# A change to a kernel

A Trainium2 kernel in Tile. Each change is traced through the code before it is run; then its result is given, and at the end why.

## The inputs

From the reference program:

~~~python
D_MODEL = 1024
BATCH = 1
SEQ = 1024
DEPTH = 2
HEAD_DIM = 64
A_Q_HEADS = 8
A_KV_HEADS = 2
WINDOW = 128
ROPE_DIM = HEAD_DIM // 4
ROPE_THETA = 500000.0
B_HEADS = 4
B_DK = 64
B_DV = 64
C_HEADS = 4
C_DK = 64
C_DV = 64
CONV_WIDTH = 4
CHUNK = 64
D_FF = -(-8 * D_MODEL // (3 * 256)) * 256
D_MIX = A_Q_HEADS * HEAD_DIM + B_HEADS * B_DV + C_HEADS * C_DV
C_CONV_CH = C_HEADS * (2 * C_DK + C_DV)
IN_SIZES = (A_Q_HEADS * HEAD_DIM, A_KV_HEADS * HEAD_DIM, A_KV_HEADS * HEAD_DIM,
            B_HEADS * B_DK, B_HEADS * B_DK, B_HEADS * B_DV, B_HEADS * B_DV,
            C_CONV_CH, C_HEADS * C_DV, C_HEADS, C_HEADS)
D_IN = sum(IN_SIZES)
NORM_EPS = 1e-6
kernel_name = 'hybrid_swa_hgrn2_gdn_block'
_drawn_inputs = setup_inputs
def setup_inputs(seed: int = 0) -> dict:
    key = jax.random.key(seed)
    ks = jax.random.split(key, 24)
    f32 = jnp.float32
    def nrm(k, shape, scale):
        return jax.random.normal(k, shape, f32) * scale
    x = nrm(ks[0], (BATCH, SEQ, D_MODEL), 1.0)
    c = nrm(ks[1], (BATCH, D_MODEL), 1.0)
    positions = jnp.broadcast_to(jnp.arange(SEQ, dtype=jnp.int32)[None, :], (BATCH, SEQ))
    ada_w = nrm(ks[2], (DEPTH, D_MODEL, 6 * D_MODEL), 0.5 * D_MODEL ** -0.5)
    ada_b = nrm(ks[3], (DEPTH, 6 * D_MODEL), 0.02)
    norm_mix = 1.0 + nrm(ks[4], (DEPTH, D_MODEL), 0.05)
    w_in = nrm(ks[5], (DEPTH, D_MODEL, D_IN), D_MODEL ** -0.5)
    attn_q_norm = 1.0 + nrm(ks[6], (DEPTH, HEAD_DIM), 0.05)
    attn_k_norm = 1.0 + nrm(ks[7], (DEPTH, HEAD_DIM), 0.05)
    attn_sinks = nrm(ks[8], (DEPTH, A_Q_HEADS), 1.0)
    hgrn_lb_logits = nrm(ks[9], (DEPTH, B_HEADS * B_DK), 1.0)
    hgrn_out_norm = 1.0 + nrm(ks[10], (DEPTH, B_DV), 0.05)
    gdn_conv_w = nrm(ks[11], (DEPTH, CONV_WIDTH, C_CONV_CH), CONV_WIDTH ** -0.5)
    gdn_a_log = jnp.log(jax.random.uniform(ks[12], (DEPTH, C_HEADS), f32, 1.0, 16.0))
    dt = jnp.exp(jax.random.uniform(ks[13], (DEPTH, C_HEADS), f32, math.log(1e-3), math.log(1e-1)))
    gdn_dt_bias = dt + jnp.log(-jnp.expm1(-dt))
    gdn_out_norm = 1.0 + nrm(ks[14], (DEPTH, C_DV), 0.05)
    w_out = nrm(ks[15], (DEPTH, D_MIX, D_MODEL), D_MIX ** -0.5)
    norm_ffn = 1.0 + nrm(ks[16], (DEPTH, D_MODEL), 0.05)
    w_gate = nrm(ks[17], (DEPTH, D_MODEL, D_FF), D_MODEL ** -0.5)
    w_up = nrm(ks[18], (DEPTH, D_MODEL, D_FF), D_MODEL ** -0.5)
    w_down = nrm(ks[19], (DEPTH, D_FF, D_MODEL), D_FF ** -0.5)
    return {'x': x, 'c': c, 'positions': positions, 'ada_w': ada_w, 'ada_b': ada_b,
            'norm_mix': norm_mix, 'w_in': w_in, 'attn_q_norm': attn_q_norm,
            'attn_k_norm': attn_k_norm, 'attn_sinks': attn_sinks, 'hgrn_lb_logits': hgrn_lb_logits,
            'hgrn_out_norm': hgrn_out_norm, 'gdn_conv_w': gdn_conv_w, 'gdn_a_log': gdn_a_log,
            'gdn_dt_bias': gdn_dt_bias, 'gdn_out_norm': gdn_out_norm, 'w_out': w_out,
            'norm_ffn': norm_ffn, 'w_gate': w_gate, 'w_up': w_up, 'w_down': w_down}
def setup_inputs(seed=0):
    import zlib
    import numpy as np
    out = dict(_drawn_inputs(seed))
    spreads = {}
    factors = {'norm_mix': 2.692,
     'attn_q_norm': 8.0,
     'attn_k_norm': 8.0,
     'attn_sinks': 64.0,
     'hgrn_out_norm': 6.624,
     'gdn_out_norm': 8.0,
     'norm_ffn': 2.793}
    for name, (base, spread) in spreads.items():
        noise = np.random.default_rng([zlib.crc32(name.encode()), seed]).standard_normal(out[name].shape)
        drawn = base * np.exp(spread * noise) if base else spread * noise
        out[name] = __import__('jax').numpy.asarray(drawn.astype(out[name].dtype))
    for name, factor in factors.items():
        out[name] = (out[name] * factor).astype(out[name].dtype)
    return out
~~~

## The kernel

This version passes the check below. Parts that the changes do not touch are left out, as marked.

~~~python
import math
from contextlib import ExitStack
import concourse.bass as bass
import concourse.tile as tile
from concourse import mybir
from concourse._compat import with_exitstack
from concourse.masks import make_identity
F32 = mybir.dt.float32
F32R = mybir.dt.float32r
I32 = mybir.dt.int32
U8 = mybir.dt.uint8
AF = mybir.ActivationFunctionType
ALU = mybir.AluOpType
AX = mybir.AxisListType
PSUM = bass.MemoryType.PSUM
DRAM = bass.MemoryType.DRAM
D = 1024
S = 1024
DEPTH = 2
DFF = 2816
HT = 512
NB = 4
EPS = 1e-6
INV_FREQ = [1.0, 0.1939227432012558, 0.03760603070259094, 0.007292664609849453,
            0.0014142135623842478, 0.00027424818836152554, 5.3182957344688475e-05,
            1.0313385246263351e-05]
LEVELS = [32, 16, 8, 4, 2, 1]
HALVES = [64] + LEVELS
NL = len(HALVES)
LN_FLOOR = 60
LN_FLOOR_LN = 60 * math.log(2.0)
C_AQ, C_AK, C_CB, C_KK, C_LF, C_BV, C_BG, C_CG = 0, 512, 768, 776, 1032, 1288, 1544, 1800
TMW = 2056
N_A, N_B, N_C = 54, 40, 82
W_AQ, W_AK, W_BQ, W_BF, W_BV, W_BG, W_CQ, W_CG, W_CB = 0, 512, 768, 1024, 1280, 1536, 1792, 2560, 2816
def bc(ap, shape):
    return ap.broadcast_to(tuple(shape))
class K:
    pass
def rsqrt(k, out, in_, n, scale, eps):
    V = k.nc.vector
    sm = k.small
    v = sm.tile([128, 16], F32, name="rs_v", tag="rs")[:, :n]
    y = sm.tile([128, 16], F32, name="rs_y", tag="rs")[:, :n]
    t = sm.tile([128, 16], F32, name="rs_t", tag="rs")[:, :n]
# ... lines 46 to 53 left out
def build_consts(k, positions):
    nc, tc = k.nc, k.tc
    cp = k.const
    G, V = nc.gpsimd, nc.vector
    t1 = k.mp.tile([128, 1024], F32, name="h_ld")
    t2 = k.mp.tile([128, 6, 128], F32, name="cv").rearrange("p a t -> p (a t)")
# ... lines 60 to 68 left out
    k.identr = cp.tile([128, 128], F32R, name="identr")
    V.tensor_copy(k.identr, idt)
    k.ident = k.identr.bitcast(F32)
    k.ones = cp.tile([128, 128], F32, name="ones")
    G.memset(k.ones, 1.0)
    yield
    def sel(ap, pattern, base, cm):
        G.affine_select(out=ap, in_=ap, pattern=pattern, compare_op=ALU.is_ge, fill=0.0,
                        base=base, channel_multiplier=cm)
    G.memset(mc, 1.0)
# ... lines 79 to 86 left out
    k.mc = cp.tile([128, NL + 1, 128], F32R, name="mcr")
    V.tensor_copy(k.mc, mc)
    k.tri = cp.tile([128, 128], F32, name="tri")
    V.tensor_copy(k.tri, mc[:, NL, :])
    G.memset(k.tri[0:64, 64:128], 0.0)
    k.lmask = cp.tile([128, 7, 64], U8, name="lmask")
    k.lmask0 = cp.tile([128, 64], F32, name="lmask0")
# ... lines 94 to 107 left out
    k.cst = cp.tile([128, 128], F32R, name="cst")
    k.cst2 = cp.tile([128, 128], F32R, name="cst2")
# ... lines 110 to 114 left out
    k.incl = cp.tile([128, 64], F32, name="incl")
    k.nstrict = cp.tile([128, 64], F32, name="nstrict")
# ... lines 117 to 125 left out
    k.amask = cp.tile([128, 128], U8, name="amask")
# ... lines 127 to 129 left out
    k.cm = cp.tile([128, 2], F32, name="cm")
# ... lines 131 to 133 left out
    k.ma1 = cp.tile([128, 1], F32, name="ma1")
# ... lines 135 to 141 left out
    k.delta = cp.tile([128, 4, 32], F32, name="delta")
# ... lines 143 to 153 left out
    rem = 2 * math.pi
    parts = []
    for _ in range(4):
        e2 = math.floor(math.log2(rem)) - 7
        v = math.floor(rem / 2.0 ** e2) * 2.0 ** e2
        parts.append(v)
        rem -= v
    parts.append(rem)
    for v in parts:
        V.scalar_tensor_tensor(out=ang, in0=nn, scalar=-v, in1=ang, op0=ALU.mult, op1=ALU.add)
    lim = float.fromhex("0x1.921fb4p+1")
    V.tensor_scalar(out=ang, in0=ang, scalar1=lim, scalar2=-lim, op0=ALU.min, op1=ALU.max)
    k.sin2 = cp.tile([128, 8, 2, 8], F32, name="sin2")
    k.cos2 = cp.tile([128, 8, 2, 8], F32, name="cos2")
# ... lines 168 to 173 left out
    k.kring = cp.tile([128, 4, 2, 128], F32R, name="kring")
    k.vring = cp.tile([128, 2, 128], F32, name="vring")
    k.sB = cp.tile([128, 2, 128], F32, name="sB")
    k.sC = cp.tile([128, 2, 128], F32, name="sC")
def layer_consts(k, l, w):
    nc = k.nc
    V = nc.vector
    lp = k.lconst
    c = K()
    row = lambda ap, n: bass.AP(tensor=ap.tensor, offset=ap.offset, ap=[[0, 128], [1, n]])
    c.gq = lp.tile([128, 2, 64], F32, name="gq")
    nc.sync.dma_start(out=c.gq[:, 0, :], in_=row(w["attn_q_norm"][l], 64))
    nc.sync.dma_start(out=c.gq[:, 1, :], in_=row(w["attn_k_norm"][l], 64))
    c.sink = lp.tile([128, 8], F32, name="sink")
    nc.sync.dma_start(out=c.sink, in_=row(w["attn_sinks"][l], 8))
    c.gbc = lp.tile([128, 2, 64], F32, name="gbc")
# ... lines 190 to 192 left out
    c.nega = lp.tile([128, 4], F32, name="nega")
# ... lines 194 to 196 left out
    c.dt = lp.tile([128, 4], F32, name="dt")
    nc.sync.dma_start(out=c.dt, in_=row(w["gdn_dt_bias"][l], 4))
    c.cw = lp.tile([128, 6, 4], F32, name="cw")
    nc.sync.dma_start(out=c.cw, in_=w["gdn_conv_w"][l])
    c.lb = c.k1 = None
    if l > 0:
        c.lb = lp.tile([128, 256], F32, name="lb")
        c.k1 = lp.tile([128, 256], F32, name="k1")
# ... lines 205 to 208 left out
        V.tensor_tensor(out=mx, in0=e[:, 0, :], in1=e[:, 1, :], op=ALU.max)
        V.tensor_tensor(out=e, in0=e, in1=bc(mx[:, None, :], (128, DEPTH, 256)), op=ALU.subtract)
        nc.scalar.activation(e, e, AF.Exp)
        V.tensor_tensor(out=mx, in0=e[:, 0, :], in1=e[:, 1, :], op=ALU.add)
        V.reciprocal(mx, mx)
        V.tensor_tensor(out=e, in0=e, in1=bc(mx[:, None, :], (128, DEPTH, 256)), op=ALU.mult)
        V.tensor_tensor(out=c.lb, in0=e[:, 0, :], in1=e[:, 1, :], op=ALU.add)
        V.tensor_tensor(out=c.lb, in0=c.lb, in1=e[:, 0, :], op=ALU.subtract)
        V.tensor_scalar(out=c.k1, in0=c.lb, scalar1=-1.0, scalar2=1.0, op0=ALU.mult, op1=ALU.add)
    return c
def attention(k, lc, h, src, r2):
    nc, tc = k.nc, k.tc
    V, A, G, T = nc.vector, nc.scalar, nc.gpsimd, nc.tensor
# ... lines 222 to 224 left out
    qs = mp.tile([128, 4, 2, 64], F32R, name="a_qs")
    qT = mp.tile([128, 4, 128], F32R, name="a_qT")
    ks = mp.tile([128, 2, 2, 2, 64], F32R, name="a_ks")
# ... lines 228 to 231 left out
    sq = mp.tile([128, 10, 64], F32, name="a_sq")
    def load(b):
        at = r2[:, 2560 + 768 * (b % 2):3328 + 768 * (b % 2)]
        nc.sync.dma_start(out=at, in_=tmr[b, :, 0:768])
        return at
    nxt = load(0)
    yield 3.0
    for b in range(NB):
# ... lines 240 to 248 left out
        ss = k.small.tile([128, 10], F32, name="a_ss")
        V.tensor_reduce(out=ss, in_=sq, op=ALU.add, axis=AX.X)
        rs = k.small.tile([128, 10], F32, name="a_rs")
        rsqrt(k, rs, ss, 10, 1.0 / 64, EPS)
        rq = k.small.tile([128, 8], F32, name="a_rq")
# ... lines 254 to 266 left out
        V.tensor_tensor(out=ps_, in0=xr, in1=s16, op=ALU.mult)
        V.tensor_tensor(out=qk[:, :, 0:8], in0=pc[:, :, 0:8], in1=ps_[:, :, 8:16], op=ALU.subtract)
        V.tensor_tensor(out=qk[:, :, 8:16], in0=pc[:, :, 8:16], in1=ps_[:, :, 0:8], op=ALU.add)
        yield 4.0
        A.activation(ks[:, :, 0], bc(qk[:, 8:10, None, :], (128, 2, 2, 64)), AF.Copy)
        for u in range(2):
            V.tensor_tensor(out=ks[:, :, 1, u, :], in0=qk[:, 8:10, :],
                            in1=ks[:, :, 0, u, :].bitcast(F32), op=ALU.subtract)
        def split_q(g):
            A.activation(qs[:, :, 0, :], qk[:, 4 * g:4 * g + 4, :], AF.Copy)
            V.tensor_tensor(out=qs[:, :, 1, :], in0=qk[:, 4 * g:4 * g + 4, :],
                            in1=qs[:, :, 0, :].bitcast(F32), op=ALU.subtract)
        split_q(0)
        yield 2.0
        pk = k.pb.tile([128, 4, 128], F32R, name="pk", tag="b")
# ... lines 282 to 284 left out
        den = k.small.tile([128, 8], F32, name="a_den")
        yield 0.5
        po = k.pb.tile([128, 4, 128], F32, name="po", tag="b")
        for g in range(2):
            pq = k.pb.tile([128, 4, 128], F32R, name="pq", tag="b")
# ... lines 290 to 297 left out
            for j0 in range(0, 4, 2):
                psc = k.pb.tile([128, 2, 2, 128], F32, name="psc", tag="b")
                for jj in range(2):
                    j = j0 + jj
                    for i in range(2):
# ... lines 303 to 305 left out
                        else:
                            T.matmul(psc[:, jj].rearrange("p a b -> p (a b)"), qT[:, j, :],
                                     k.kring[:, 2 * g + i].rearrange("p a b -> p (a b)"),
                                     start=(i == 0), stop=(i == 1))
                if not first:
                    A.activation(sc[:, j0:j0 + 2, :], psc[:, :, 1 - cur, :], AF.Copy)
                V.copy_predicated(sc[:, j0:j0 + 2, :], bc(k.amask[:, None, :], (128, 2, 128)), psc[:, :, cur, :])
            yield 1.5
            mx = k.small.tile([128, 4], F32, name="a_mx")
# ... lines 315 to 317 left out
            nm = k.small.tile([128, 4], F32, name="a_nm")
# ... lines 319 to 323 left out
            es_ = k.small.tile([128, 4], F32, name="a_es")
# ... lines 325 to 331 left out
            pt = k.pb.tile([128, 4, 128], F32, name="pt", tag="b")
# ... lines 333 to 335 left out
            G.affine_select(out=ptc, in_=ptc, pattern=[[0, 4], [1, 128]],
                            compare_op=ALU.is_ge, fill=0.0, base=0, channel_multiplier=-1)
            if not first:
                A.activation(ptp, pt, AF.Copy)
                G.affine_select(out=ptp, in_=ptp, pattern=[[0, 4], [-1, 128]],
# ... lines 341 to 343 left out
            T.matmul(og, k.vring[:, cur, 64 * g:64 * g + 64], ptc.rearrange("p a b -> p (a b)"),
                     start=True, stop=first)
            if not first:
                T.matmul(og, k.vring[:, 1 - cur, 64 * g:64 * g + 64],
                         ptp.rearrange("p a b -> p (a b)"), start=False, stop=True)
            if g == 0:
                yield 0.0
        ot = mp.tile([128, 4, 128], F32, name="a_ot", tag="fo")
# ... lines 352 to 354 left out
class Finish:
    def __init__(self, k, mixr, gate, t0, b, pt, junk, swapped=False):
        self.k, self.mixr, self.t0, self.b, self.pt, self.junk, self.swapped = k, mixr, t0, b, pt, junk, swapped
        self.g4 = gate.rearrange("p (h d) -> p h d", d=64)
        self.sq = k.mp.tile([128, 4, 64], F32, name="f_sq", tag="f1")
        self.ss = k.small.tile([128, 4], F32, name="f_ss")
    def part(self, po, rows=slice(0, 128)):
        nc = self.k.nc
        p4 = po.rearrange("p (h d) -> p h d", d=64)
        for j in range(4):
            nc.scalar.activation(self.junk[rows, j, :], p4[:, j, :], AF.Square, accum_out=self.ss[rows, j:j + 1])
        nc.vector.tensor_tensor(out=self.sq[rows], in0=p4, in1=self.g4[rows], op=ALU.mult)
    def rest(self):
        k = self.k
        nc = k.nc
        r = k.small.tile([128, 4], F32, name="f_r")
        rsqrt(k, r, self.ss, 4, 1.0 / 64, EPS)
        nc.vector.tensor_tensor(out=self.sq, in0=self.sq, in1=bc(r[:, :, None], (128, 4, 64)), op=ALU.mult)
        yield 6.0
        pt = self.pt()
        for p in range(2):
            nc.tensor.transpose(pt[:, p, :], self.sq[:, 2 * p:2 * p + 2, :].rearrange("p a b -> p (a b)"), k.ident)
        ot = k.mp.tile([128, 4, 128], F32, name="f_ot", tag="fo")
        if self.swapped:
# ... lines 379 to 384 left out
def hgrn(k, lc, l, h, src, r2):
    nc, tc = k.nc, k.tc
    V, A, G, T = nc.vector, nc.scalar, nc.gpsimd, nc.tensor
    tmr = src.tm.rearrange("(b p) c -> p b c", p=128)
    mixr = src.mix.rearrange("(a p) t -> p a t", p=128)
    E = r2[:, 0:2048].rearrange("p (a l t) -> p a l t", a=2, l=NL + 1)
# ... lines 391 to 397 left out
    ld = mp.tile([128, 1024], F32, name="h_ld")
    kk, lf, vv, gate = (ld[:, 256 * i:256 * i + 256] for i in range(4))
    def load(b):
        nc.sync.dma_start(out=ld[:, 0:512], in_=tmr[:, b, C_KK:C_KK + 512])
    load(0)
    yield 3.0
    for b in range(NB):
        nc.sync.dma_start(out=ld[:, 512:1024], in_=tmr[:, b, C_BV:C_BV + 512])
        nc.sync.dma_start(out=qT, in_=src.bq.rearrange("(a p) t -> p a t", p=128)[:, :, 128 * b:128 * b + 128])
        lfh = mp.tile([128, 256], F32R, name="h_lfh")
        A.activation(lfh, lf, AF.Copy)
        lfl = mp.tile([128, 256], F32R, name="h_lfl")
        V.tensor_tensor(out=lfl, in0=lf, in1=lfh.bitcast(F32), op=ALU.subtract)
        yield 1.5
        pk = k.pb.tile([128, 2, 128], F32, name="hpk", tag="b")
# ... lines 413 to 415 left out
        for p in range(2):
            for hf in range(2):
                pd = k.pb.tile([128, 512], F32, name="pd", tag="b")
# ... lines 419 to 423 left out
        pe = k.pb.tile([128, 256], F32, name="pe", tag="b")
# ... lines 425 to 438 left out
        for lv in ((0, 1, 2, 3), (4, 5, 6)):
            pl = [k.pb.tile([128, 4, 2, 64], F32, name=f"pl{r}", tag="b") for r in range(2)]
# ... lines 441 to 466 left out
        po = k.pb.tile([128, 256], F32, name="hpo", tag="b")
        pu = k.pb.tile([128, 2, 128], F32, name="hpu", tag="b")
# ... lines 469 to 488 left out
        fin = Finish(k, mixr, gate, 4, b, lambda: k.pb.tile([128, 2, 128], F32, name="hf_pt", tag="b"),
# ... lines 490 to 492 left out
def gdn(k, lc, h, src, r4):
    nc, tc = k.nc, k.tc
    V, A, G, T = nc.vector, nc.scalar, nc.gpsimd, nc.tensor
    tmr = src.tm.rearrange("(b p) c -> p b c", p=128)
    mixr = src.mix.rearrange("(a p) t -> p a t", p=128)
    TT = r4[0][:, 0:512].rearrange("p (h t) -> p h t", h=4)
    CT = r4[0][:, 512:1024].rearrange("p (h t) -> p h t", h=4)
    AD = r4[1].rearrange("p (j c) -> p j c", c=32)
# ... lines 501 to 504 left out
    L = r4[3][:, 768:1024].rearrange("p (h d) -> p h d", h=4)
    RR = k.mp.tile([128, 2, 4, 64], F32, name="g_RR")
# ... lines 507 to 511 left out
    def load(b):
        cv = mp.tile([128, 6, 128], F32, name="cv")
        nc.sync.dma_start(out=cv, in_=src.cv.rearrange("(a p) t -> p a t", p=128)[:, :, 128 * b:128 * b + 128])
        return cv
    cb = mp.tile([128, NB, 8], F32, name="cb")
    nc.sync.dma_start(out=cb, in_=tmr[:, :, C_CB:C_CB + 8])
    be = mp.tile([128, NB, 4], F32, name="be")
    bh = mp.tile([128, NB, 4], F32, name="bh")
    gg = mp.tile([128, NB, 4], F32, name="gg")
    t1 = mp.tile([128, NB, 4], F32, name="gt1")
# ... lines 522 to 532 left out
    gm = mp.tile([128, NB, 2, 4], F32, name="gm")
# ... lines 534 to 537 left out
    pg = k.pc.tile([128, 64], F32, name="pg", tag="c")
# ... lines 539 to 542 left out
    eg = mp.tile([128, 2, NB, 4], F32, name="eg")
    A.activation(eg.rearrange("p a b h -> p (a b h)"), pg[:, 0:32], AF.Exp)
    gl = mp.tile([128, NB, 2, 2], F32, name="gl")
# ... lines 546 to 548 left out
    ggh = mp.tile([128, NB, 4], F32R, name="ggh")
    V.tensor_copy(ggh, gg)
    ggl = mp.tile([128, NB, 4], F32R, name="ggl")
    V.tensor_tensor(out=ggl, in0=gg, in1=ggh.bitcast(F32), op=ALU.subtract)
    yield 1.0
    hm = lambda hh: (hh % 2) * 2 + hh // 2
    fl = lambda ap: ap.rearrange("p a b -> p (a b)")
    for b in range(NB):
        for c in range(2):
            nc.sync.dma_start(out=gate[64 - 64 * c:128 - 64 * c, :], in_=tmr[64 * c:64 * c + 64, b, C_CG:C_CG + 256])
        pa = k.pc.tile([128, 2, 4, 64], F32, name="pa", tag="c")
        pv = k.pc.tile([128, 4, 64], F32, name="pv", tag="c")
# ... lines 561 to 566 left out
        sq = mp.tile([128, 8, 64], F32, name="g_sq", tag="g2")
        ss = k.small.tile([128, 8], F32, name="g_ss")
# ... lines 569 to 571 left out
        rr = k.small.tile([128, 8], F32, name="g_rr")
# ... lines 573 to 581 left out
        kd = mp.tile([128, 4, 64], F32, name="g_kd")
        G.tensor_tensor(out=kd, in0=kn, in1=bc(eg[:, 1, b, :, None], (128, 4, 64)), op=ALU.mult)
        qd = mp.tile([128, 4, 64], F32, name="g_qd")
        V.tensor_tensor(out=qd, in0=qn, in1=bc(eg[:, 0, b, :, None], (128, 4, 64)), op=ALU.mult)
        grs = []
        for nm, gs in (("grh", ggh), ("grl", ggl)):
            gr = mp.tile([128, 4, 64], F32R, name=nm)
# ... lines 589 to 594 left out
        p1 = k.pc.tile([128, 4, 128], F32, name="g_p1", tag="c")
        p2 = k.pc.tile([128, 2, 128], F32, name="g_p2", tag="c")
# ... lines 597 to 605 left out
        pd = k.pc.tile([128, 4, 64], F32, name="g_pd", tag="c")
# ... lines 607 to 609 left out
        Li = mp.tile([128, 4, 64], F32, name="g_Li", tag="g1b")
# ... lines 611 to 613 left out
        pkk = [k.pc.tile([128, 2, 128], F32, name=f"pkk{r}", tag="c") for r in range(2)]
# ... lines 615 to 620 left out
        AT = mp.tile([128, 4, 64], F32, name="g_AT", tag="g1")
        qkT = mp.tile([128, 2, 2, 64], F32, name="g_qkT")
# ... lines 623 to 625 left out
        at_d = mp.tile([128, 4, 32], F32, name="at_d")
# ... lines 627 to 632 left out
        U = mp.tile([128, 4, 32], F32, name="g_U")
        G.tensor_copy(U, k.delta)
        for j in range(31, 0, -1):
# ... lines 636 to 644 left out
                                       in1=U[:, i, 0:j], op0=ALU.mult, op1=ALU.add)
            if j % 8 == 4:
                yield 2.0
            if j == 28:
                p3 = k.pc.tile([128, 2, 2, 64], F32, name="g_p3", tag="c")
                for j in range(2):
                    T.transpose(fl(p3[:, j]), fl(qd[:, 2 * j:2 * j + 2, :]), k.ident)
                A.activation(wq[:, :, 1:3, :], p3, AF.Copy)
        for q in range(4):
            rows = slice(32 * q, 32 * q + 32)
            V.transpose(TT[rows, :, 32 * q:32 * q + 32].rearrange("p m (i w) -> p i m w", w=8), fl(U[rows]))
        yield 2.0
        px = k.pc.tile([128, 2, 4, 64], F32, name="g_px", tag="c")
        for hh in range(4):
            T.matmul(px[:, :, hh, :], TT[:, hm(hh), :], RR[:, :, hh, :], start=True, stop=True)
        x1 = mp.tile([128, 2, 4, 64], F32, name="g_x1", tag="g2")
        A.activation(x1, px, AF.Copy)
        yield 1.0
        pz = k.pc.tile([128, 2, 4, 64], F32, name="g_pz", tag="c")
        for hh in range(4):
            T.matmul(pz[:, :, hh, :], CT[:, hm(hh), :], x1[:, :, hh, :], start=True, stop=True)
        V.tensor_tensor(out=RR, in0=RR, in1=pz, op=ALU.add)
        yield 1.0
        px2 = k.pc.tile([128, 2, 4, 64], F32, name="g_px2", tag="c")
        for hh in range(4):
            T.matmul(px2[:, :, hh, :], TT[:, hm(hh), :], RR[:, :, hh, :], start=True, stop=True)
        wu = mp.tile([128, 2, 4, 64], F32, name="g_wu", tag="g2")
        A.activation(wu, px2, AF.Copy)
        yield 1.0
        pw = k.pc.tile([128, 2, 2, 64], F32, name="g_pw", tag="c")
        for p in range(2):
            T.transpose(fl(pw[:, p]), fl(wu[:, 0, 2 * p:2 * p + 2, :]), k.ident)
        A.activation(wq[:, :, 0:4:3, :], pw, AF.Copy)
        yield 1.0
        vn = mp.tile([128, 4, 64], F32, name="g_vn", tag="g1b")
        fin = Finish(k, mixr, gate, 6, b, lambda: k.pc.tile([128, 2, 128], F32, name="gf_pt", tag="c"), wu[:, 0], True)
        for c in range(2):
            cols = slice(64 * c, 64 * c + 64)
            oth = slice(64 - 64 * c, 128 - 64 * c)
            pop = k.pc.tile([128, 512], F32, name="g_po", tag="c")
            pq = pop[:, 0:256]
            pu = pop[:, 256:384].rearrange("p (a d) -> p a d", a=2)
            for p in range(2):
                T.matmul(pq[:, 128 * p:128 * p + 128], fl(wq[:, p, 2 * c:2 * c + 2, :]), k.sC[:, p, :],
                         start=(p == 0), stop=False, skip_group_check=True)
            V.tensor_tensor(out=fl(vn[cols]), in0=fl(wu[cols, 1]), in1=pq[cols], op=ALU.subtract)
            yield 0.8
            for p in range(2):
                for r in range(2):
                    hh = 2 * p + r
                    T.matmul(pu[64 * r:64 * r + 64, p, :], kd[cols, hh, :], vn[cols, hh, :],
                             start=False, stop=True, skip_group_check=True)
            for p in range(2):
                for r in range(2):
                    hh = 2 * p + r
                    T.matmul(pq[oth, 64 * hh:64 * hh + 64], qkT[cols, r, p, :], vn[cols, hh, :],
                             start=False, stop=True, skip_group_check=True)
            for p in range(2):
                for r in range(2):
                    rows = slice(64 * r, 64 * r + 64)
                    sv = k.sC[rows, p, 64 * r:64 * r + 64]
                    V.scalar_tensor_tensor(out=sv, in0=sv, scalar=gl[rows, b, c, p:p + 1],
                                           in1=pu[rows, p, :], op0=ALU.mult, op1=ALU.add)
            fin.part(pq[oth], oth)
            yield 1.0
        yield from fin.rest()
class Dense:
    def __init__(self, k):
        self.k = k
    def load(self, spec, into=None):
        k = self.k
        nc = k.nc
        kind, shp, parts = spec
        raw = k.wp.tile([128, 1056], F32, name="wraw")
        n = shp[0] * shp[1]
        v = raw[:, 0:n].rearrange("p (a b) -> p a b", a=shp[0])
        for sub, ap in parts:
            nc.sync.dma_start(out=sub(v), in_=ap)
        if kind == "raw":
            return v
        if into:
            hi, lo = into
        else:
            hi = k.wp.tile([128, 1056], F32R, name="whi")
            lo = k.wp.tile([128, 1056], F32R, name="wlo")
        nc.scalar.activation(hi[:, 0:n], raw[:, 0:n], AF.Copy)
        nc.vector.tensor_tensor(out=lo[:, 0:n], in0=raw[:, 0:n], in1=hi[:, 0:n].bitcast(F32), op=ALU.subtract)
        vw = lambda t: t[:, 0:n].rearrange("p (a b) -> p a b", a=shp[0])
        return vw(hi), vw(lo)
    def run(self, pieces, ahead=3):
        units = [(i, u) for i, (us, fn) in enumerate(pieces) for u in us]
        got = [[] for _ in pieces]
        nxt = done = 0
        for i, (us, fn) in enumerate(pieces):
            while nxt < len(units) and nxt < done + max(ahead, len(us)):
                pi, u = units[nxt]
                got[pi].append(self.load(u))
                nxt += 1
            fn(*got[i])
            got[i] = None
            done += len(us)
def whole(ap):
    return [(lambda v: v, ap)]
def unit(ap, a, b):
    return ("w", (a, b), whole(ap))
def mm3(k, out, lh, ll, rh, rl, first, last):
    T = k.nc.tensor
    T.matmul(out, lh, rh, start=first, stop=False)
    T.matmul(out, lh, rl, start=False, stop=False)
    T.matmul(out, ll, rh, start=False, stop=last)
    k.tick(0.64 if out.shape[-1] > 300 else 0.32)
def stg(k, name):
    return k.stg.tile([128, 512], F32, name=name, tag="stg")
def slot(k, which, name, dt=F32R):
    return k.act.tile([128, 8, HT], dt, name=name, tag=which)
class Norm:
    def __init__(self, k):
        self.k = k
    def sq(self, m, x):
        k = self.k
        if m == 0:
            self.acc = k.stg.tile([128, HT], F32, name="n_acc", tag="nacc", bufs=1)
            k.nc.scalar.activation(self.acc, x, AF.Square)
        else:
            sq = stg(k, "n_sq")
            k.nc.scalar.activation(sq, x, AF.Square)
            k.nc.vector.tensor_tensor(out=self.acc, in0=self.acc, in1=sq, op=ALU.add)
    def stat(self):
        k = self.k
        ps = k.pd.tile([128, 4], F32, name="n_ps", tag="d")
        for b in range(4):
            k.nc.tensor.matmul(ps[:, b:b + 1], self.acc[:, 128 * b:128 * b + 128], k.ones[:, 0:1], start=True, stop=True)
        r = k.small.tile([128, 4], F32, name="n_r")
        rsqrt(k, r, ps, 4, 1.0 / D, EPS)
        self.rd = self.acc.rearrange("p (b t) -> p b t", b=4)
        k.nc.vector.tensor_tensor(out=self.rd, in0=bc(k.ident[:, None, :], (128, 4, 128)),
                                  in1=bc(r[:, :, None], (128, 4, 128)), op=ALU.mult)
    def apply(self, x, acol, bcol, which, done):
        k = self.k
        nc = k.nc
        pr = k.pd.tile([128, HT], F32, name="n_pr", tag="d")
        nc.tensor.matmul(pr, k.ones, self.rd.rearrange("p b t -> p (b t)"), start=True, stop=True)
        hi = slot(k, "hi" + which, "hhi")
        lo = slot(k, "lo" + which, "hlo")
        done(hi, lo)
        for i in range(8):
            xn = stg(k, "n_xn")
            nc.vector.tensor_tensor(out=xn, in0=x[i], in1=pr, op=ALU.mult)
            nc.scalar.activation(hi[:, i, :], xn, AF.Identity, bias=bcol[:, i:i + 1], scale=acol[:, i:i + 1])
            nc.gpsimd.tensor_scalar(out=xn, in0=xn, scalar1=acol[:, i:i + 1], scalar2=bcol[:, i:i + 1],
                                    op0=ALU.mult, op1=ALU.add)
            nc.vector.tensor_tensor(out=lo[:, i, :], in0=xn, in1=hi[:, i, :].bitcast(F32), op=ALU.subtract)
            if i < 7:
                yield
def p_pieces(k, l, h, lc, st):
    nc = k.nc
    V, A, G, T = nc.vector, nc.scalar, nc.gpsimd, nc.tensor
    dst = st.dst
    wf, wt, wk = k.w["w_in_f"][l], k.w["w_in_t"][l], k.w["w_in_k"][l]
    tmr = dst.tm.rearrange("(b p) c -> p b c", p=128)
    out = []
    st.conv_ev = []
    def fm_mm(u):
        hi, lo = st.h
        ps = k.pd.tile([128, HT], F32, name="p_fm", tag="d")
        for i in range(8):
            mm3(k, ps, u[0][:, i, :], u[1][:, i, :], hi[:, i, :], lo[:, i, :], i == 0, i == 7)
        return ps
    def conv(j):
        def grab(ps, xin):
            A.activation(xin[:, 3:515], ps, AF.Copy)
            if h == 0:
                G.memset(xin[:, 0:3], 0.0)
            else:
                G.tensor_copy(xin[:, 0:3], k.carry[:, j, :])
            G.tensor_copy(k.carry[:, j, :], xin[:, 512:515])
        def ev(xin):
            cw = lc().cw
            acc = stg(k, "ca")
            A.activation(acc, xin[:, 0:512], AF.Copy, scale=cw[:, j, 0:1])
            for q in range(1, 4):
                V.scalar_tensor_tensor(out=acc, in0=xin[:, q:q + 512], scalar=cw[:, j, q:q + 1], in1=acc,
                                       op0=ALU.mult, op1=ALU.add)
            th = xin[:, 0:HT]
            A.activation(th, acc, AF.Tanh, scale=0.5)
            V.scalar_tensor_tensor(out=acc, in0=th, scalar=1.0, in1=acc, op0=ALU.add, op1=ALU.mult)
            nc.sync.dma_start(out=dst.cv[128 * j:128 * j + 128, :], in_=acc)
        def fn(u):
            ps = fm_mm(u)
            xin = k.stg.tile([128, 516], F32, name="cx", tag="cx", bufs=1)
            grab(ps, xin)
            ev(xin)
        st.conv_ev.append((grab, ev))
        return fn
    def bq(j):
        def fn(u):
            ps = fm_mm(u)
            o = stg(k, "bqo")
            A.activation(o, ps, AF.Copy)
            nc.sync.dma_start(out=dst.bq[128 * j:128 * j + 128, :], in_=o)
        return fn
    def put(o, b0, per, c0, n):
        nc.sync.dma_start(out=tmr[:, b0:b0 + per, c0:c0 + n], in_=o.rearrange("p (b c) -> p b c", b=per))
    def ev_copy(c0, n):
        def fn(ps, b0, per):
            o = stg(k, "tmo")[:, 0:per * n]
            A.activation(o, ps, AF.Copy)
            put(o, b0, per, c0, n)
        return fn
    def ev_gate(c0, gi):
        def fn(ps, b0, per):
            o = stg(k, "tmg")
            A.activation(o, ps, AF.Tanh, scale=0.5)
            V.scalar_tensor_tensor(out=o, in0=o, scalar=1.0, in1=ps, op0=ALU.add, op1=ALU.mult)
            o3 = o.rearrange("p (h d) -> p h d", d=64)
            G.tensor_tensor(out=o3, in0=o3, in1=bc(lc().gbc[:, gi:gi + 1, :], (128, 8, 64)), op=ALU.mult)
            put(o, b0, per, c0, 256)
        return fn
# ... lines 863 to 882 left out
    def tm(n, ev):
        def fn(ua, ub):
            hi, lo = st.h
            per = 2 if n <= 256 else 1
            for b0 in range(0, NB, per):
                ps = k.pd.tile([128, HT], F32, name="p_tm", tag="d")
                for bi in range(per):
                    b = b0 + bi
                    for i in range(8):
                        u = (ua, ub)[i // 4]
                        mm3(k, ps[:, n * bi:n * bi + n], hi[:, i, 128 * b:128 * b + 128], lo[:, i, 128 * b:128 * b + 128],
                            u[0][:, i % 4, :], u[1][:, i % 4, :], i == 0, i == 7)
                ev(ps[:, 0:per * n], b0, per)
        return fn
    def tmu(ap, n):
        return [unit(ap[half], 4, n) for half in range(2)]
    for j in range(6):
        out.append(([unit(wf[j], 8, 128)], conv(j)))
# ... lines 901 to 911 left out
def new_x(k, m):
    return k.xp.tile([128, HT], F32, name="xt", tag="xt")
def o_pieces(k, l, h, st, lead):
    nc = k.nc
    V, T = nc.vector, nc.tensor
    wo = k.w["w_out"][l]
    out = []
    def fn_(m0, n):
        def fn(*us):
            hi, lo = st.mix
            pss = [k.pd.tile([128, HT], F32, name="o_ps", tag="d") for _ in us]
            for ks in ((6, 7), (4, 5), (0, 1, 2, 3)):
                for ps, u in zip(pss, us):
                    for i in ks:
                        mm3(k, ps, u[0][:, i, :], u[1][:, i, :], hi[:, i, :], lo[:, i, :], i == 6, i == 3)
            for m, ps in zip(range(m0, m0 + n), pss):
                if st.xslot and m == 0:
                    st.xt = slot(k, st.xslot, "xs", F32)
                x = st.xt[:, m, :] if st.xslot else new_x(k, m)
# ... lines 931 to 935 left out
    m = 0
    while m < 8:
        n = lead if m == 0 else 1
        out.append(([unit(wo[m + i], 8, 128) for i in range(n)], fn_(m, n)))
        m += n
    return out
def f_pieces(k, l, h, st, final):
    nc = k.nc
    V, A, T = nc.vector, nc.scalar, nc.tensor
    wg, wu, wd = k.w["w_gate"][l], k.w["w_up"][l], k.w["w_down"][l]
    NF = DFF // 128
# ... lines 947 to 954 left out
    def gu(f):
        def fn(ug, uu):
            hi, lo = st.hf
            pss = []
            for u in (ug, uu):
                ps = k.pd.tile([128, HT], F32, name="gu_ps", tag="d")
                for i in range(8):
                    mm3(k, ps, u[0][:, i, :], u[1][:, i, :], hi[:, i, :], lo[:, i, :], i == 0, i == 7)
                pss.append(ps)
            t = stg(k, "g_t")
# ... lines 965 to 967 left out
            gt = k.gp.tile([128, 2, HT], F32R, name="gt", tag="gt")
            A.activation(gt[:, 0, :], t, AF.Copy)
            V.tensor_tensor(out=gt[:, 1, :], in0=t, in1=gt[:, 0, :].bitcast(F32), op=ALU.subtract)
            st.g[f] = gt
        return fn
    def down(fs, m, last):
        def fn(u):
            n = len(fs)
            ps = k.pd.tile([128, HT], F32, name="dn_ps", tag="d")
            for i, f in enumerate(fs):
# ... lines 978 to 990 left out
    for gi, fs in enumerate(groups):
        for f in fs:
            out.append(([unit(wg[f], 8, 128), unit(wu[f], 8, 128)], gu(f)))
        for m in range(8):
            out.append(([unit(wd[m, :, fs[0]:fs[-1] + 1, :], len(fs), 128)],
                        down(fs, m, gi == ng - 1)))
    return out
def store_out(k, h, m, x):
    k.nc.sync.dma_start(out=k.out[h, m], in_=x)
def x_load(k, st, h, f):
    x = new_x(k, f)
    k.nc.sync.dma_start(out=x, in_=k.w["x"][h, f])
    st.x0.append(x)
    st.np.sq(f, x)
def ada_unit(k, l, j):
    return ("raw", (8, 128), [(lambda v: v.rearrange("p a c -> p (a c)"), k.w["ada_w"][l, j])])
def first_pieces(k, st, np_, bcg, lcs):
    nc, T, V, A = k.nc, k.nc.tensor, k.nc.vector, k.nc.scalar
    mod, adab = k.mod[0], k.adab[0]
    who = "VVVGVGVVVGVVVGVV"
# ... lines 1011 to 1016 left out
    def aload():
        i = len(raws) // 2
        for q in (1, 0):
            raw = k.gp.tile([128, D], F32, name="adag", tag="gt")
            nc.sync.dma_start(out=raw, in_=k.w["ada_w"][0, 8 * q + i])
            raws.append(raw)
    def ada(i):
        if len(raws) <= 2 * i:
            aload()
        for q in (1, 0):
            ada_dot(k, raws[2 * i + 1 - q], mod[:, 8 * q + i:8 * q + i + 1], who[2 * i + 1 - q] == "G")
        m2, b2 = (t[:, 0:16].rearrange("p (q m) -> p q m", q=2)[:, :, i] for t in (mod, adab))
        V.tensor_tensor(out=m2, in0=m2, in1=b2, op=ALU.add)
        V.scalar_tensor_tensor(out=k.am[0][:, i:i + 1], in0=mod[:, 8 + i:9 + i], scalar=1.0, in1=k.gain[0][:, 0, i:i + 1],
                               op0=ALU.add, op1=ALU.mult)
# ... lines 1032 to 1039 left out
    pr = k.pc.tile([128, HT], F32, name="n_pr", tag="c")
    T.matmul(pr, k.ones, st.np.rd.rearrange("p b t -> p (b t)"), start=True, stop=True)
    hi, lo = st.h = slot(k, "hiA", "hhi"), slot(k, "loA", "hlo")
    ps, us, at = [], [], []
    for i in range(8):
# ... lines 1045 to 1048 left out
        if i < np_:
            into = None if i >= 4 else (wh[:, 1024 * i:1024 * i + 1024], wl[:, 1024 * i:1024 * i + 1024])
            us.append(dn.load(unit(wf[i], 8, 128), into))
            ps.append((k.pd if i < 3 else k.pb).tile([128, HT], F32, name="p_fm", tag="d" if i < 3 else "b"))
# ... lines 1053 to 1056 left out
        A.activation(hi[:, i, :], xn, AF.Copy)
        V.tensor_tensor(out=lo[:, i, :], in0=xn, in1=hi[:, i, :].bitcast(F32), op=ALU.subtract)
        for p, u in enumerate(us):
            for a in range(at[p], i + 1):
                mm3(k, ps[p], u[0][:, a, :], u[1][:, a, :], hi[:, a, :], lo[:, a, :], a == 0, a == 7)
            at[p] = i + 1
    xin = slot(k, "hiB", "cxs", F32).rearrange("p a t -> p (a t)")
# ... lines 1064 to 1067 left out
def ada_flush(k):
    for l, j, n in k.ada_pend:
        m = k.mod[l][:, j:j + n]
        k.nc.vector.tensor_tensor(out=m, in0=m, in1=k.adab[l][:, j:j + n], op=ALU.add)
    k.ada_pend = []
def ada_dot(k, raw, out, pool=False):
    if pool:
        k.nc.gpsimd.tensor_tensor(out=raw, in0=raw, in1=k.cond, op=ALU.mult)
        k.nc.scalar.activation(raw, raw, AF.Copy, scale=0.5, accum_out=out)
    else:
        k.nc.vector.scalar_tensor_tensor(out=raw, in0=raw, scalar=0.5, in1=k.cond, op0=ALU.mult, op1=ALU.mult,
                                         accum_out=out)
def ada_bg(k, l, j):
    def fn(raw):
        ada_dot(k, raw.rearrange("p a c -> p (a c)"), k.mod[l][:, j:j + 1])
        p = k.ada_pend
        if p and p[-1][0] == l and p[-1][1] + p[-1][2] == j:
            p[-1] = (l, p[-1][1], p[-1][2] + 1)
        else:
            p.append((l, j, 1))
    return fn
def derive(k, l, which):
    V = k.nc.vector
    if which == 0:
        V.scalar_tensor_tensor(out=k.am[l], in0=k.mod[l][:, 8:16], scalar=1.0, in1=k.gain[l][:, 0, :], op0=ALU.add, op1=ALU.mult)
    elif which == 1:
        V.scalar_tensor_tensor(out=k.af[l], in0=k.mod[l][:, 32:40], scalar=1.0, in1=k.gain[l][:, 1, :], op0=ALU.add, op1=ALU.mult)
    elif which == 2:
        V.tensor_scalar(out=k.gth[l], in0=k.mod[l][:, 40:48], scalar1=0.5, scalar2=None, op0=ALU.mult)
def split_mix(k, src, which):
    nc = k.nc
    hi = slot(k, "hi" + which, "mhi")
    lo = slot(k, "lo" + which, "mlo")
    for i in (6, 7, 4, 5, 0, 1, 2, 3):
        raw = stg(k, "mraw")
        nc.sync.dma_start(out=raw, in_=src.mix[128 * i:128 * i + 128, :])
        nc.scalar.activation(hi[:, i, :], raw, AF.Copy)
        nc.vector.tensor_tensor(out=lo[:, i, :], in0=raw, in1=hi[:, i, :].bitcast(F32), op=ALU.subtract)
    return hi, lo
class Weaver:
    def __init__(self, gens):
        self.gens = []
        for g, n in gens:
            self.add(g, n)
    def add(self, g, n):
        self.gens.append([g, 0, n, 0.0])
    def step(self, now=1e9):
        while True:
            c = [v for v in self.gens if v[3] <= now]
            if not c:
                return False
            e = min(c, key=lambda v: v[1] / v[2])
            try:
                lat = next(e[0])
            except StopIteration:
                self.gens.remove(e)
                continue
            e[1] += 1
            e[3] = (now if now < 1e8 else 0.0) + lat
            return True
class Pace:
    def __init__(self):
        self.wv, self.rate, self.credit, self.clock, self.busy = None, 0.0, 0.0, 0.0, False
    def __call__(self, dt):
        self.clock += dt
        if self.wv is None or self.busy:
            return
        self.credit = min(self.credit + dt * self.rate, 6.0)
        self.busy = True
        while self.credit >= 1.0 and self.wv.step(self.clock):
            self.credit -= 1.0
            self.clock += 0.4
        if not self.wv.gens:
            self.wv = None
        self.busy = False
def chain(*fs):
    for f in fs:
        yield from f()
@with_exitstack
def tile_hybrid(ctx, tc, names, aps, out):
    nc = tc.nc
    k = K()
    k.nc, k.tc = nc, tc
    w = k.w = dict(zip(names, aps))
    k.out = out
    tp = lambda **kw: ctx.enter_context(tc.tile_pool(**kw))
    k.const = tp(name="const", bufs=1)
    k.small = tp(name="small", bufs=4)
    k.lconst = tp(name="lconst", bufs=1)
    k.xp = tp(name="xp", bufs=10)
    k.act = tp(name="act", bufs=1)
    k.wp = tp(name="wp", bufs=3)
    k.stg = tp(name="stg", bufs=3)
    k.pd = tp(name="pd", bufs=3, space=PSUM)
    k.pb = tp(name="pb", bufs=3, space=PSUM)
    k.pc = tp(name="pc", bufs=2, space=PSUM)
    k.dram = tp(name="dram", bufs=1, space=DRAM)
    k.carry = k.const.tile([128, 6, 3], F32, name="carry")
    k.cond = k.const.tile([128, D], F32, name="cond")
    k.mod, k.adab, k.gain, k.am, k.af, k.gth = [], [], [], [], [], []
    nc.sync.dma_start(out=k.cond, in_=bass.AP(tensor=w["c"].tensor, offset=w["c"].offset, ap=[[0, 128], [1, D]]))
    for l in range(DEPTH):
        k.mod.append(k.const.tile([128, 48], F32, name=f"mod{l}"))
        k.adab.append(k.const.tile([128, 48], F32, name=f"adab{l}"))
        nc.scalar.dma_start(out=k.adab[l], in_=w["ada_b"][l])
        k.gain.append(k.const.tile([128, 2, 8], F32, name=f"gain{l}"))
        for i, n in enumerate(("norm_mix", "norm_ffn")):
            nc.scalar.dma_start(out=k.gain[l][:, i, :], in_=w[n][l])
        k.am.append(k.const.tile([128, 8], F32, name=f"am{l}"))
        k.af.append(k.const.tile([128, 8], F32, name=f"af{l}"))
        k.gth.append(k.const.tile([128, 8], F32, name=f"gth{l}"))
    k.xd = [[[w["x"][h, m] for m in range(8)] for h in range(2)]]
    k.xd += [[[k.dram.tile([128, HT], F32, name=f"xd{h}{m}") for m in range(8)] for h in range(2)]]
    k.gp = tp(name="gp", bufs=4)
    ct = k.gp.tile([128, D], F32, name="ct", tag="gt")
    nc.scalar.activation(ct, k.cond, AF.Tanh, scale=0.5)
    nc.vector.scalar_tensor_tensor(out=k.cond, in0=ct, scalar=1.0, in1=k.cond, op0=ALU.add, op1=ALU.mult)
    k.mp = tp(name="mp", bufs=1)
    k.tick = Pace()
    bcg = build_consts(k, w["positions"])
    lcs = []
    sts = {}
    for l in range(DEPTH):
        for h in range(2):
            s = sts[(l, h)] = K()
            s.g, s.x, s.x0 = {}, [], []
            s.nf, s.np = Norm(k), Norm(k)
            s.xslot = "hiA" if (l, h) == (DEPTH - 1, 1) else None
            s.nxt = None
            if l > 0:
                sts[(l - 1, h)].nxt = s
            s.dst = K()
            i = f"{l}{h}"
            s.dst.tm = k.dram.tile([HT, TMW], F32, name="tm" + i)
            s.dst.bq = k.dram.tile([256, HT], F32, name="bq" + i)
            s.dst.cv = k.dram.tile([768, HT], F32, name="cv" + i)
            s.dst.mix = k.dram.tile([1024, HT], F32, name="mix" + i)
    act = lambda fn: ([], fn)
    def xp(l, h):
        return sts[(0, h)].x0 if l == 0 else sts[(l - 1, h)].x
    def spread(gen):
        def fn():
            next(gen, None)
        return [act(fn) for _ in range(8)]
    def apply_p(l, h, which):
        def gen():
            s = sts[(l, h)]
            def done(hi, lo):
                s.h = hi, lo
            x = xp(l, h)
            m = 0
            for _ in s.np.apply(x, k.am[l], k.mod[l][:, 0:8], which, done):
                if l > 0:
                    nc.sync.dma_start(out=k.xd[l][h][m], in_=x[m])
                m += 1
                yield
            if l > 0:
                nc.sync.dma_start(out=k.xd[l][h][7], in_=x[7])
        return spread(gen())
    def apply_f(l, h, which):
        def gen():
            s = sts[(l, h)]
            def done(hi, lo):
                s.hf = hi, lo
            yield from s.nf.apply(s.x, k.af[l], k.mod[l][:, 24:32], which, done)
        return spread(gen())
    def stat_p(l, h):
        return act(lambda: sts[(l, h)].np.stat())
    def stat_f(l, h):
        return act(lambda: sts[(l, h)].nf.stat())
    def xu(f):
        return act(lambda: x_load(k, sts[(0, 1)], 1, f))
    def scr(which):
        t = slot(k, which, "scr", F32).rearrange("p a t -> p (a t)")
        return t
    def quart(t):
        return [t[:, 1024 * i:1024 * i + 1024] for i in range(4)]
    def begin_m(l, h, which):
        def fn():
            s = sts[(l, h)]
            r1, r2 = scr("hi" + which), scr("lo" + which)
            lc = lcs[l]
            s.wv = Weaver([(gdn(k, lc, h, s.dst, quart(r1)), N_C),
                           (chain(lambda: hgrn(k, lc, l, h, s.dst, r2),
                                  lambda: attention(k, lc, h, s.dst, r2)), N_A + N_B)])
        return act(fn)
    def begin_m_gdn(l, h):
        def fn():
            s = sts[(l, h)]
            r4 = [k.gp.tile([128, 2, HT], F32, name="scg", tag="gt").rearrange("p a t -> p (a t)") for _ in range(4)]
            s.wv = Weaver([(gdn(k, lcs[l], h, s.dst, r4), N_C)])
        return act(fn)
    def begin_m_rest(l, h, which):
        def fn():
            s = sts[(l, h)]
            r1, r2 = scr("hi" + which), scr("lo" + which)
            for v in s.wv.gens:
                v[1:3] = [0, v[2] - v[1]]
            s.wv.add(hgrn(k, lcs[l], l, h, s.dst, r2), N_B)
            s.wv.add(attention(k, lcs[l], h, s.dst, r1), N_A)
        return act(fn)
    def end_m(l, h):
        def fn():
            while sts[(l, h)].wv.step():
                pass
        return act(fn)
    def begin_o(l, h, which):
        def fn():
            sts[(l, h)].mix = split_mix(k, sts[(l, h)].dst, which)
        return act(fn)
    def ada(l, j):
        return ([ada_unit(k, l, j)], ada_bg(k, l, j))
    def weave(ps, extra):
        n = len(ps)
        r = []
        e = 0
        for i, p in enumerate(ps):
            r.append(p)
            while e < len(extra) and (e + 1) * n <= (i + 1) * len(extra):
                r.append(extra[e])
                e += 1
        return r
    def early(ps, acts):
        r = list(acts[:2])
        acts = acts[2:]
        for i, p in enumerate(ps):
            r.append(p)
            r += acts[:2]
            acts = acts[2:]
        return r + list(acts)
    def pace(key, steps, us):
        def fn():
            k.tick.wv, k.tick.rate = sts[key].wv, steps / us
        return act(fn)
    P = lambda l, h: p_pieces(k, l, h, lambda: lcs[l], sts[(l, h)])
    O = lambda l, h: o_pieces(k, l, h, sts[(l, h)], 3 if (l, h) == (0, 0) else 1)
    F = lambda l, h: f_pieces(k, l, h, sts[(l, h)], l == DEPTH - 1)
    der = lambda l, wh: act(lambda: (ada_flush(k), derive(k, l, wh)))
    new_lc = act(lambda: lcs.append(layer_consts(k, 1, w)))
    def rest_consts():
        for _ in bcg:
            pass
    TF, NS = 343.0, N_A + N_B + N_C
# ... lines 1311 to 1317 left out
    NP = 5
# ... lines 1319 to 1322 left out
    cvp = [0, 1, 3, 4, 5, 6]
    q = [u for i, u in enumerate(q) if i not in cvp[:NP]]
    nq = 7 - NP
    xs = [xu(i) for i in range(8)]
# ... lines 1327 to 1332 left out
    NQ = 3
# ... lines 1334 to 1359 left out
_INS = ["x", "c", "positions", "ada_w", "ada_b", "norm_mix", "w_in_f", "w_in_t", "w_in_k", "attn_q_norm", "attn_k_norm",
        "attn_sinks", "hgrn_lb_logits", "hgrn_out_norm", "gdn_conv_w", "gdn_a_log", "gdn_dt_bias", "gdn_out_norm",
        "w_out", "norm_ffn", "w_gate", "w_up", "w_down"]
def lay_in(inputs):
    import numpy as np
    a = {n: np.asarray(v) for n, v in inputs.items()}
    L = DEPTH
    def blocks(w, half=1):
        n = w.shape[-1]
        return w.reshape(L, half, D // (128 * half), 128, n).transpose(0, 1, 3, 2, 4)
    def cols(w):
        return w.reshape(L, 8, 128, -1, 128).transpose(0, 3, 2, 1, 4)
    w = a.pop("w_in")
    a["w_in_f"] = cols(np.concatenate([w[:, :, W_CQ:W_CQ + 768], w[:, :, W_BQ:W_BQ + 256]], axis=2))
    tm = (W_CG, W_BF, W_BV, W_BG, W_AQ, W_AQ + 256)
# ... lines 1375 to 1390 left out
def lay_out(o):
    import numpy as np
    return np.ascontiguousarray(o.transpose(0, 3, 1, 2).reshape(1, S, D))
def kernel(**inputs):
# ... lines 1395 to 1400 left out
    for name, a in lay_in(inputs).items():
        arrays[f"in_{name}_dram"] = a
        args.append(nc.dram_tensor(f"in_{name}_dram", a.shape, _mybir.dt.from_np(a.dtype), kind="ExternalInput").ap())
    out = nc.dram_tensor("out_0_dram", (2, 8, 128, HT), F32, kind="ExternalOutput").ap()
# ... lines 1405 to 1409 left out
~~~

## The check

Each version is built for the chip and then run in the instruction-level simulator with its race detector on. The run must end, and the outputs must be finite and agree with the reference within bounds. A version can fail by a data race, a semaphore race, a deadlock, NaN or inf, wrong values, a read of memory that it has not written, or a refusal by the build. The simulator fills memory that was never written with NaN and refuses most reads of bytes that still belong to an earlier tile. Tile gives a tile its slot at its first write; tiles of one tag take their slots in the order in which the code first writes them, while other ready work may be reordered; a deadlock over slots is found when the kernel is built.

## Change 1, to the kernel above

~~~diff
--- before.py
+++ after.py
@@ -727,8 +727,19 @@
         else:
             hi = k.wp.tile([128, 1056], F32R, name="whi")
             lo = k.wp.tile([128, 1056], F32R, name="wlo")
+        ap = parts[0][1]
+        key = ap.tensor.name, ap.offset
+        kept = k.kept.pop(key, None)
+        if kept is not None:
+            nc.sync.dma_start(out=lo[:, 0:n].bitcast(F32), in_=kept)
         nc.scalar.activation(hi[:, 0:n], raw[:, 0:n], AF.Copy)
-        nc.vector.tensor_tensor(out=lo[:, 0:n], in0=raw[:, 0:n], in1=hi[:, 0:n].bitcast(F32), op=ALU.subtract)
+        while len(k.keep) > 1:
+            nc.sync.dma_start(**k.keep.pop(0))
+        if kept is None:
+            nc.vector.tensor_tensor(out=lo[:, 0:n], in0=raw[:, 0:n], in1=hi[:, 0:n].bitcast(F32), op=ALU.subtract)
+            k.kept[key] = k.dram.tile([128, n], F32, name=f"kept{len(k.seen)}")
+            k.seen.append(key)
+            k.keep.append(dict(out=k.kept[key], in_=lo[:, 0:n].bitcast(F32)))
         vw = lambda t: t[:, 0:n].rearrange("p (a b) -> p a b", a=shp[0])
         return vw(hi), vw(lo)
     def run(self, pieces, ahead=3):
@@ -1184,6 +1195,7 @@
     nc.vector.scalar_tensor_tensor(out=k.cond, in0=ct, scalar=1.0, in1=k.cond, op0=ALU.add, op1=ALU.mult)
     k.mp = tp(name="mp", bufs=1)
     k.tick = Pace()
+    k.kept, k.keep, k.seen = {}, [], []
     bcg = build_consts(k, w["positions"])
     lcs = []
     sts = {}
~~~

### Trace

1. The diff, hunk by hunk.
   - In `Dense.load`, `key` is the tensor name and offset of the first part, and `k.kept.pop(key, None)` looks up a DRAM tile.
   - On a hit, a sync DMA fills `lo[:, 0:n]` from that tile.
   - The `while len(k.keep) > 1` loop issues postponed stores on the sync queue.
   - On a miss, the old subtraction runs, a DRAM tile `[128, n]` named `kept{len(k.seen)}` is made, and a store description goes into `k.keep`.
   - In `tile_hybrid`, three empty containers are set up before `build_consts`.
   - The tags touched are `wlo` (bufs=3), any `into` tiles, and the new DRAM names. No PSUM bank and no hand-written semaphore is touched.

2. Operands. `lo[:, 0:n].bitcast(F32)` is F32 like the kept tile, so the DMA casts nothing and is allowed on the sync queue. Both ends are SBUF and DRAM, never PSUM. The partition axis is dim 0 with 128 rows. `n` is `shp[0] * shp[1]`: 1024 for `unit(wf[j], 8, 128)`, and at most 1056 by the width of `raw`. The kept tile is `[128, n]` with the same `n` on a hit, because the same unit comes back. Shapes and bounds agree.

3. Could two units share a key? `wf[j]` differs in offset by `j`, and the leading layer index differs too. `ap[half]` differs by half, and `wd[m, :, fs[0]:...]` differs by `m` and `fs[0]`. `wg` and `wu` are different tensors by name. Units whose specs sit in the left-out part of `p_pieces` cannot be examined. Among the printed ones the key identifies the data. DRAM tile names grow with `k.seen`, one per miss, so no two kept tiles share a tag in the bufs=1 `dram` pool.

4. Is the kept value right? `lo` is `raw - hi`, and weights do not change between halves, so a stored `lo` would equal a recomputed one. `hi` is still made from `raw` in both cases. The arithmetic is sound whenever the store happened before the read.

5. The postponed queue, run by hand over misses numbered 0, 1, 2, and so on.
   - Load 0: `k.keep` is empty, nothing is popped, and after the append it is [0].
   - Load 1: the length is 1, nothing is popped, then [0, 1].
   - Load 2: the length is 2, store 0 is issued, one entry remains, then [1, 2].
   - Load 3: store 1 is issued, then [2, 3].
   
   Store i is therefore issued in load i+2. Buffer `wlo` for load i+2 takes the slot of load i-1, whose store was issued in load i+1. During a run of misses the three slots suffice, and each source is still live when its store is traced.

6. The `into` loads of `first_pieces` (`i < 4`) use slices of `wl`. Stores 0, 1 and 2 are issued in loads 2, 3 and 4, and stores 3 and 4 in later miss loads, before any hit can occur. The allocation of `wl` lies in left-out lines, so its reuse is not followed further. Tile's access tracking covers the added read in any case.

7. Now a hit after misses. Let X be the last miss of a stretch and W the one before it, so `k.keep` is [W, X]. The first hit issues W because the length is 2, and leaves [X]. The second hit finds length 1, for which `while len(k.keep) > 1` is false. It appends nothing, since the append is under `if kept is None`. The third, tenth and last hits behave the same. X stays unissued throughout a stretch of hits. The "raw" units return earlier still and do not advance the queue.

8. Who writes `k.kept[X]` before its first read? The only writer is the store description in `k.keep`, while the dictionary entry is made immediately at the miss. When X comes round for the other half of the sequence, `kept = k.kept.pop(key, None)` returns its tile and `nc.sync.dma_start(out=lo..., in_=kept)` is traced. The question is whether a later miss pushed X out in between.

9. The piece order sits in left-out lines of `tile_hybrid`, so the argument should not need it. Take Z, the last miss of the whole program. `P`, `O` and `F` are each built per `(l, h)`, and the weights are indexed by `l` only (`wf = ...[l]`, `k.w["w_out"][l]`, `w_gate`, `w_up`, `w_down`). Each printed unit is therefore loaded for h = 0 and again for h = 1: the first a miss, the second a hit. After Z no miss follows, so the queue can never hold two entries with Z at the front. The printed loop never issues Z. No flush is added by the diff, and the diff touches no other place that could drain `k.keep`. Z's second use thus reads a DRAM tile that nothing in the program writes. This holds for every order of phases.

10. An earlier instance is likely too. If the layer-0 projections for h = 1 directly follow those for h = 0, their last unit is hit while its store is still pending. The read is then traced before the tile's first write.

11. Could a slot deadlock come before that? With X pending, X's `wlo` slot stays held, since its release awaits a store traced much later, and further `wlo` tiles share the other two slots. By itself that store is ready work and may be moved ahead. It becomes circular only if it must also follow the premature DRAM read of step 10, and the `wlo` tile that this read fills can get no slot but X's, since the store waits for the read. So a cycle is possible, but it depends on the order in unprinted lines and on the builder accepting the unwritten read. For Z there is no store at all, hence no such cycle, only the unwritten read.

12. Would Z's read be harmless? It fills `lo` of a weight, which `mm3` uses as `rl` or `ll` in a matmul into an output path. The memory holds the simulator's NaN fill, so NaN would follow if the read itself were let through. The read is met first.

13. Other neighbours. The hit's DMA and the missing subtraction are exclusive writers of `lo`, and Tile adds the waits before the matmuls. The Trainium skill, on DMA, says that two DMAs on one queue are not ordered and that a dependent one needs the first's completion semaphore. Where the store is traced before the read, Tile's dependency supplies that wait. Where there is no store, there is nothing to wait for.

14. Weighing. The read of Z's never-written kept tile is certain in every phase order. The cycle of step 11 is only possible, and NaN is a later consequence. The forecast is a failure by a read of unwritten memory, at the DMA that refills `lo` from a kept tile whose store is still in `k.keep`.

Verdict before the run: it reads memory that it has not written, or goes out of bounds (chance of passing: 3 in 100).

### Result

The version produced NaN or inf.

~~~text
NonfiniteError: kept243_24231 has 49152 nan elements, 100%
~~~

## Trying a fix

Steps 7 to 9 found this: kept243 is a kept tile whose store never left `k.keep`. Its 49152 elements, 100% NaN, are 128 x 384, a `wd` unit with three blocks in `fs`, likely the last miss. A hit must drain the whole queue before its own read.

~~~diff
--- before.py
+++ after.py
@@ -731,9 +731,9 @@
         key = ap.tensor.name, ap.offset
         kept = k.kept.pop(key, None)
+        while len(k.keep) > (1 if kept is None else 0):
+            nc.sync.dma_start(**k.keep.pop(0))
         if kept is not None:
             nc.sync.dma_start(out=lo[:, 0:n].bitcast(F32), in_=kept)
         nc.scalar.activation(hi[:, 0:n], raw[:, 0:n], AF.Copy)
-        while len(k.keep) > 1:
-            nc.sync.dma_start(**k.keep.pop(0))
         if kept is None:
             nc.vector.tensor_tensor(out=lo[:, 0:n], in0=raw[:, 0:n], in1=hi[:, 0:n].bitcast(F32), op=ALU.subtract)
~~~

Every hit now issues all pending stores before its refill of `lo`, so each kept tile has a traced writer before its reader, also when the hit is on the newest miss. Misses keep their lag of two loads, and no tile or byte is added. The drained stores read `wlo` slots not yet taken over, so no slot cycle should arise. The main risk is a second fault, in the left-out lines around `wl`, which the NaN hid. Chance of passing: 88 in 100.

The patched version passed the check.

The run confirms that every kept tile is written before its hit reads it; the patched version was not run on a chip. The patch cures the fault. It gives up the postponement where a hit follows: then the newest store goes out one load after its miss, so "Misses keep their lag of two loads" holds only for consecutive misses. "A hit must drain the whole queue" is stricter than needed: a hit needs only the store of the tile that it reads to be issued before its read. Naming a `wd` unit is a guess, since the group sizes are left out. No run tested the move of the loop above the `hi` activation alone.

## Why change 1 failed

The code gives this rule: a store released only by a later miss never comes after the final one. Before the change nothing depended on such a store, because `load` recomputed `lo` from `raw` and `hi` each time. The patched version drains the queue on a hit before the hit's own read, and Tile orders that read behind the store. A chip would be harmed too (not run): the failing program contains no such store, so `lo` would take whatever the DRAM held and enter `mm3`.

The trace in hindsight. The cause was reached, by steps 7 to 9, with step 9 decisive: "The printed loop never issues Z." The kind of failure was misjudged. Step 12 says "NaN would follow if the read itself were let through. The read is met first", but the run reported NaN in the kept tile itself. Step 14's "failure by a read of unwritten memory" repeats this.

Step 10's "An earlier instance is likely too" rested on unprinted order; the message names kept243, so an earlier one is unlikely. The build gave a program, so step 11's possible cycle did not occur. Step 6 rested on left-out lines of `first_pieces` and on unprinted order for "before any hit can occur".

To carry over. When a change postpones stores in a queue that only further stores push forward, follow the last entry to its first read and check that something issues it before that read. In this simulator an unwritten DRAM tile that is read can be reported as NaN in that tile.
